# A change to a kernel

A Trainium2 kernel in raw Bass. Each change is traced through the code before it is run; then its result is given, and at the end why.

## The inputs

From the reference program:

~~~python
D_MODEL = 1024
BATCH = 1
SEQ = 256
DEPTH = 2
D_FF = 2816
EPS = 1e-6
FOURIER_GROUPS = 8
FOURIER_GROUP_DIM = 128
FOURIER_WIDTH = FOURIER_GROUPS * FOURIER_GROUP_DIM
DIL_PAIRS = ((128, 1), (512, 4), (2048, 16))
DIL_HEADS_PER_GROUP = 2
DIL_HEAD_DIM = 64
DIL_HEADS = DIL_HEADS_PER_GROUP * len(DIL_PAIRS)
DIL_WIDTH = DIL_HEADS * DIL_HEAD_DIM
DIL_OUT_WIDTH = DIL_HEADS_PER_GROUP * DIL_HEAD_DIM
DIFF_HEADS = 4
DIFF_HEAD_DIM = 64
DIFF_QK_WIDTH = DIFF_HEADS * 2 * DIFF_HEAD_DIM
DIFF_V_DIM = 2 * DIFF_HEAD_DIM
DIFF_V_WIDTH = DIFF_HEADS * DIFF_V_DIM
SUBLN_EPS = 1e-5
Q_BLOCK = 128
IN_WIDTH = FOURIER_WIDTH + 3 * DIL_WIDTH + 2 * DIFF_QK_WIDTH + DIFF_V_WIDTH
N_BRANCHES = 3
NUM_BUCKETS = 32
MAX_DISTANCE = 1024
N_BIAS_HEADS = DIL_HEADS + DIFF_HEADS
NEG_INF = -1e30
DEPTH_2 = 1
MOBA_HEADS = 8
MOBA_HEAD_DIM = 128
MOBA_WIDTH = MOBA_HEADS * MOBA_HEAD_DIM
MOBA_BLOCK = 256
MOBA_TOPK = 3
MOBA_QCHUNK = 32
ROPE_DIM = MOBA_HEAD_DIM // 4
ROPE_THETA = 500000.0
def setup_inputs(seed=0):
    out = dict(first_inputs(seed))
    for name, value in second_inputs(seed + 1).items():
        if name != "x":
            out[name + "_2"] = value
    return out
def setup_inputs(seed=0):
    import zlib
    import numpy as np
    out = dict(_drawn_inputs(seed))
    spreads = {}
    factors = {}
    for name, (base, spread) in spreads.items():
        noise = np.random.default_rng([zlib.crc32(name.encode()), seed]).standard_normal(out[name].shape)
        drawn = base * np.exp(spread * noise) if base else spread * noise
        out[name] = jnp.asarray(drawn.astype(out[name].dtype))
    for name, factor in factors.items():
        out[name] = (out[name] * factor).astype(out[name].dtype)
    return out
~~~

## The kernel

This version passes the check below. Parts that the changes do not touch are left out, as marked.

~~~python
import math
from contextlib import ExitStack
import concourse.bass as bass
from concourse import mybir
# ... lines 5 to 10 stand in the diff
P = 128
TOK = 256
TT = TOK // P
D = 1024
DC = D // P
LAYERS = 2
D_FF = 2816
FF_TILES = D_FF // P
# ... lines 19 to 24 stand in the diff
DIL_GROUPS, DIL_SLOTS, DH = 3, 2, 64
DIFF_HEADS = 4
BIAS_HEADS = DIL_GROUPS * DIL_SLOTS + DIFF_HEADS
BUCKETS, MAX_DISTANCE = 32, 1024
# ... lines 29 to 36 left out
MIX_TILES = -(-MIX_BLOCKS // TILE_BLOCKS)
# ... lines 38 to 42 left out
OUTS = DC // 2
# ... lines 44 to 46 left out
ROT = 32
ADA = 6 * DC
ADA_TILES = ADA * DC // TILE_BLOCKS
SEC_BLOCKS = 16 * DC + 8 * DC + (4 + 4 + 8 + 1) * DC + 8 * DC + DC * 4 * DC + DC * DC
SEC_TILES = ADA_TILES + -(-SEC_BLOCKS // TILE_BLOCKS)
DENSE_TILES = LAYERS * LAYER_TILES + SEC_TILES
# ... lines 53 to 58 stand in the diff
LP = LP_LAM + 4 * DH
# ... lines 60 to 66 stand in the diff
KONST = K_ROT + ROT
def build(nc, stream, experts, x_in, konst_in, layer_in, cols_in, relb_in, onehot_in, glaw_in,
          router_in, brouter_in, bout_in, bias_rows, out):
    with ExitStack() as ctx:
        def sb(name, shape, dt=F32):
            return ctx.enter_context(nc.sbuf_tensor(name, shape, dt))
        def sem(name):
# ... lines 74 to 83 stand in the diff
        cols = sb("cols", [P, COLS])
        glaw = sb("glaw", [RANK, 512])
        router = sb("router", [P, DC, EXPERTS])
        brouter = sb("brouter", [P, EXPERTS])
        bout = sb("bout", [EXPERTS, D])
# ... lines 89 to 99 stand in the diff
                v = v.rearrange("p (a b c) -> p a b c", b=shape[1], c=shape[2])
            return v
        bias = carve(0, BIAS_HEADS, TT, TOK)
        vecs = carve(5120, BIAS_HEADS, VEC)
        relb = carve(10240, BIAS_HEADS, P)
        onehot = carve(11520, 4, VEC)
        x_tok = carve(13568, TT, D)
# ... lines 107 to 131 left out
        gv = carve(11008, TT, D)
# ... lines 133 to 137 left out
        gtmp = carve(19200, GLA_HEADS * TOK)
        go = carve(4096, DC, TOK)
        merged2 = carve(0, DC, TOK)
        sg2 = carve(16128, 2, 2, TOK)
# ... lines 142 to 156 stand in the diff
        topw = small[:, 52:56]
        ident = konst[:, K_ID:K_ID + P]
# ... lines 159 to 165 stand in the diff
        dch = konst[:, K_DCH:K_DCH + 2 * P].rearrange("p (a b) -> p a b", b=P)
        cosT = konst[0:ROT, K_COS:K_COS + TOK]
        sinT = konst[0:ROT, K_SIN:K_SIN + TOK]
        rotT = konst[0:ROT, K_ROT:K_ROT + ROT]
        def level_mask(i):
            return konst[:, K_LEVEL + i * P:K_LEVEL + (i + 1) * P]
        ff_banks = (0, 1, 3, 0, 1)
        SSUM, DOWN = 2, 4
        tile_landed = [sem(f"tile_landed{i}") for i in range(RING)]
        tile_used = sem("tile_used")
        moe_landed = [sem(f"moe_landed{i}") for i in range(MOE_RING)]
        moe_used = sem("moe_used")
        konst_landed, x_landed, par_landed = sem("konst_landed"), sem("x_landed"), sem("par_landed")
        rel_landed = sem("rel_landed")
        xt_ready, xt_taken = sem("xt_ready"), sem("xt_taken")
        vec_ready, vec_taken = sem("vec_ready"), sem("vec_taken")
        rows_written, bias_landed = sem("rows_written"), sem("bias_landed")
        x_ready = sem("x_ready")
        sq_ready, ssum_ready, std_ready, h_ready = (
            sem("sq_ready"), sem("ssum_ready"), sem("std_ready"), sem("h_ready"))
        gu_ready, silu_ready, act_ready = sem("gu_ready"), sem("silu_ready"), sem("act_ready")
        proj_ready, proj_taken = sem("proj_ready"), sem("proj_taken")
        logits_ready, scores_made, max_ready = sem("logits_ready"), sem("scores_made"), sem("max_ready")
        exp_ready, probs_ready = sem("exp_ready"), sem("probs_ready")
        pt_ready, pt_taken = sem("pt_ready"), sem("pt_taken")
        o_ready, o_taken = sem("o_ready"), sem("o_taken")
        osq_ready, ossum_ready, ostd_ready, yc_ready = (
            sem("osq_ready"), sem("ossum_ready"), sem("ostd_ready"), sem("yc_ready"))
        lamdot_ready, lamexp_ready = sem("lamdot_ready"), sem("lamexp_ready")
        dft1_ready, dft1_taken = sem("dft1_ready"), sem("dft1_taken")
        dft2_ready, dft2_taken = sem("dft2_ready"), sem("dft2_taken")
        gates_ready, sig_ready, ys_ready, merged_ready = (
            sem("gates_ready"), sem("sig_ready"), sem("ys_ready"), sem("merged_ready"))
        out_ready = sem("out_ready")
        cact_ready, ada_ready, mod_ready = sem("cact_ready"), sem("ada_ready"), sem("mod_ready")
        rot_ready, rot_taken, roped = sem("rot_ready"), sem("rot_taken"), sem("roped")
        z_ready, zb_ready, sp_ready = sem("z_ready"), sem("zb_ready"), sem("sp_ready")
        diff_ready, decay_ready, k_decayed = sem("diff_ready"), sem("decay_ready"), sem("k_decayed")
        qk_decayed = sem("qk_decayed")
        lev_ready, lev_taken, added, scores_done = (
            sem("lev_ready"), sem("lev_taken"), sem("added"), sem("scores_done"))
        go_ready, go_taken, gla_ready = sem("go_ready"), sem("go_taken"), sem("gla_ready")
# ... lines 208 to 226 stand in the diff
                self.taken = 0
            def take(self, k=1):
                t, b = divmod(self.n, TILE_BLOCKS)
                if b == 0:
                    self.pe.wait_ge(tile_landed[t % RING], (self.l * GROUPS + t // RING + 1) * 16)
                assert b + k <= TILE_BLOCKS
                self.n += k
                self.taken = k
                return ring[:, t % RING, b * P:(b + k) * P]
            def used(self, mm):
                start = self.n - self.taken
# ... lines 238 to 243 stand in the diff
            sp.dma_start(x_tok[:, :, :], x_in.rearrange("(t p) d -> p t d", p=P)).then_inc(x_landed, 16)
            for s in range(RING):
                sp.dma_start(ring[:, s, :], stream[s]).then_inc(tile_landed[s], 16)
            whole = DENSE_TILES // RING
            with sp.Fori(1, whole) as g:
                for s in range(RING):
                    sp.wait_ge(tile_used, g * RING + (s + 1 - RING))
                    sp.dma_start(ring[:, s, :], stream[g * RING + s]).then_inc(tile_landed[s], 16)
# ... lines 252 to 268 stand in the diff
        @block.gpsimd
        def _(pool):
            pool.dma_start(konst[:, :], konst_in).then_inc(konst_landed, 16)
            pool.dma_start(lp_all[:, :, :], layer_in).then_inc(par_landed, 16)
            pool.dma_start(cols[:, :], cols_in).then_inc(par_landed, 16)
# ... lines 274 to 278 left out
            pool.dma_start(bout[:, :], bout_in).then_inc(par_landed, 16)
# ... lines 280 to 286 left out
            for v in range(len(LEVELS) + 1):
# ... lines 288 to 290 left out
                pool.tensor_tensor(kd[:, :, :], gqk[:, GLA_HEADS:, :],
                                   expd.rearrange("p (h t) -> p h t", t=TOK), ALU.mult).then_inc(k_decayed, 1)
        @block.scalar
        def _(a):
            step = Steps(a, act_step)
            def norm(l, n, eps, scale=1.0 / D):
                a.wait_ge(x_ready, l * NORMS + n + 1)
                nc.scalar.activation(sq[:, :, :], x[:, :, :], ACT.Square).then_inc(sq_ready, 1)
# ... lines 299 to 301 left out
            def ffn_tile(l, f, i, g=0):
                s = (i - 1) % 5
                a.wait_ge(gu_ready, l * (2 * FF_TILES) + g * 5 + (f * FF_TILES + i + 1))
# ... lines 305 to 312 left out
            for i in range(BIAS_HEADS):
                a.wait_ge(vec_ready, i + 1)
                nc.scalar.activation(vecs[:, i, :], ps[:, i % 4, :], ACT.Copy).then_inc(vec_taken, 1)
            nc.scalar.activation(small[:, 16:24], cols[:, C_X:C_X + DC], ACT.Silu).then_inc(cact_ready, 1)
            with a.Fori(0, LAYERS) as l:
# ... lines 318 to 322 left out
                def take_proj(r):
# ... lines 324 to 334 left out
                    nc.scalar.activation(dst, bank, ACT.Copy).then_inc(proj_taken, 1)
# ... lines 336 to 349 left out
                def take_pt(u):
                    a.wait_ge(pt_ready, l * UNITS + u + 1)
                    n = 768 if u < DIL_UNITS else 256
                    nc.scalar.activation(PT[:, u % 2, 0:n], ps[:, 4:6, :].rearrange("p a b -> p (a b)")[:, 0:n],
                                         ACT.Copy).then_inc(pt_taken, 1)
                def take_o(i):
                    a.wait_ge(o_ready, l * 5 + i + 1)
                    if i == 0:
                        nc.scalar.activation(ob[:, :], ps[:, 6, 0:TOK], ACT.Copy).then_inc(o_taken, 1)
                    else:
                        hh = i - 1
                        nc.scalar.activation(oc[:, hh, :], ps[:, 7 - hh % 2, 0:TOK], ACT.Copy).then_inc(o_taken, 1)
# ... lines 362 to 373 left out
                nc.scalar.activation(sq[:, 0:4, :], oc[:, :, :], ACT.Square).then_inc(osq_ready, 1)
# ... lines 375 to 379 left out
                for g in range(FOURIER_GROUPS):
                    a.wait_ge(dft1_ready, l * FOURIER_GROUPS + g + 1)
                    nc.scalar.activation(dft1[:, g % 2, :], ps[:, g % 2, :], ACT.Copy).then_inc(dft1_taken, 1)
# ... lines 383 to 424 left out
            for u in range(HEADS + 2):
                if u < HEADS:
                    exps2(u)
                if 1 <= u <= HEADS:
                    a.wait_ge(pt_ready, U0 + u)
                    nc.scalar.activation(mPT[:, (u - 1) % 2, :], ps[:, 4, 0:384], ACT.Copy).then_inc(pt_taken, 1)
                if u >= 2:
                    a.wait_ge(o_ready, LAYERS * 5 + u - 1)
                    nc.scalar.activation(oa[:, u - 2, :], ps[:, 6 + u % 2, 0:TOK], ACT.Copy).then_inc(o_taken, 1)
# ... lines 434 to 445 left out
            for i in range(OUTS):
                a.wait_ge(go_ready, i + 1)
                nc.scalar.activation(go[:, 2 * i:2 * i + 2, :], ps[:, 4 + i, :].rearrange("p (a b) -> p a b", b=TOK),
                                     ACT.Copy).then_inc(go_taken, 1)
            a.wait_ge(go_taken, OUTS)
            nc.scalar.activation(sq[:, :, :], go[:, :, :], ACT.Square).then_inc(osq_ready, 1)
# ... lines 452 to 454 left out
            for m in range(DC):
# ... lines 456 to 458 left out
                for j in range(2):
                    c = C_BMERGE + j * DC + m
                    e = nc.scalar.activation(sg2[:, m % 2, j, :], ps[:, 2 + 2 * (m % 2), j * TOK:(j + 1) * TOK], ACT.Sigmoid,
                                             bias=cols[:, c:c + 1])
                e.then_inc(sig_ready, 1)
            norm(LAYERS, 2, EPS2)
            for t in range(TT):
# ... lines 466 to 475 stand in the diff
                a.wait_ge(ytok_ready, i + 1)
                nc.scalar.activation(y_tok[:, t, half * 256:half * 256 + 256], ps[:, i % 4, 0:256],
                                     ACT.Copy).then_inc(ytok_taken, 1)
        @block.vector
        def _(v):
            step = Steps(v, dve_step)
            def add_level(i):
                for t in range(TT):
# ... lines 484 to 488 left out
                    nc.vector.tensor_tensor(dst, sc, mask, ALU.mult).then_inc(lev_taken, 1)
# ... lines 490 to 505 left out
            def ffn_tile(l, f, i, g=0):
                s = (i - 1) % 5
                v.wait_ge(silu_ready, l * (2 * FF_TILES) + g * 5 + (f * FF_TILES + i + 1))
                nc.vector.tensor_tensor(act[:, s, :], silu[:, s, :], ps[:, ff_banks[s], TOK:2 * TOK],
                                        ALU.mult).then_inc(act_ready, 1)
            def ffn(l, f):
# ... lines 512 to 516 left out
                v.wait_ge(tile_used, l * LAYER_TILES + (FFN2 if f else 0) + FF_TILES)
# ... lines 518 to 528 left out
            first_k = step.k
            with v.Fori(0, LAYERS) as l:
# ... lines 531 to 545 left out
                def scores(u):
# ... lines 547 to 550 left out
                    if u < DIL_UNITS:
                        slot, qt = divmod(u, TT)
# ... lines 553 to 560 left out
                    nc.vector.scalar_tensor_tensor(out=dst, in0=lo, scalar=DH ** -0.5, in1=bi, op0=ALU.mult,
                                                   op1=ALU.add).then_inc(scores_made, 1)
# ... lines 563 to 595 left out
                for m in range(DC):
# ... lines 597 to 602 left out
                    nc.vector.tensor_tensor(merged[:, m, :], sg[:, m % 2, 0, :], sg[:, m % 2, 2, :], ALU.add).then_inc(merged_ready, 1)
# ... lines 604 to 613 left out
            norm(LAYERS, 0, cols[:, C_GFIN:C_GFIN + DC], out=x).then_inc(x_ready, 1)
# ... lines 615 to 625 left out
            for i in range(HEADS):
# ... lines 627 to 632 left out
                nc.vector.tensor_tensor(qs, qs, rt, ALU.add).then_inc(roped, 1)
                v.wait_ge(roped, i + 1)
            U0 = LAYERS * UNITS
            for u in range(HEADS + 1):
                if u < HEADS:
# ... lines 638 to 640 left out
                    nc.vector.scalar_tensor_tensor(out=mS[:, u % 2, :], in0=ps[:, u % 2, 0:384], scalar=P ** -0.5, in1=causal,
                                                   op0=ALU.mult, op1=ALU.add).then_inc(scores_made, 1)
# ... lines 643 to 645 left out
                    nc.vector.tensor_reduce(small[:, c + 1:c + 2], mS[:, u % 2, 128:384], AX.X, ALU.max, negate=True).then_inc(max_ready, 1)
                if u >= 1:
# ... lines 648 to 652 left out
                    nc.vector.tensor_scalar(mS[:, w % 2, 128:384], mS[:, w % 2, 128:384], small[:, 25 + c:26 + c], None, ALU.mult).then_inc(probs_ready, 1)
# ... lines 654 to 664 left out
            for i, s in enumerate((P,) + LEVELS):
# ... lines 666 to 672 left out
                nc.vector.tensor_tensor(gv_[:, :, 1, :], bv[:, :, 1, :], ref, ALU.subtract).then_inc(diff_ready, 1)
# ... lines 674 to 676 left out
                nc.vector.tensor_tensor(qd[:, :, :], gqk[:, 0:GLA_HEADS, :], expd.rearrange("p (h t) -> p h t", t=TOK), ALU.mult).then_inc(qk_decayed, 1)
# ... lines 678 to 690 left out
            nc.vector.tensor_tensor(go[:, :, :], go[:, :, :], gr[:, :, :], ALU.mult).then_inc(gla_ready, 1)
            for m in range(DC):
# ... lines 693 to 696 left out
                nc.vector.tensor_tensor(merged2[:, m, :], sg2[:, m % 2, 0, :], sg2[:, m % 2, 1, :], ALU.add).then_inc(merged_ready, 1)
# ... lines 698 to 708 left out
            for t in range(TT):
                step(nc.vector.tensor_tensor(lgt[:, t, :], ps[:, 3, t * EXPERTS:(t + 1) * EXPERTS], brouter[:, :], ALU.add))
                step(nc.vector.max(top8, lgt[:, t, :]))
                step(nc.vector.max_index(topi, top8, lgt[:, t, :]))
                step(nc.vector.tensor_copy(topf, topi[:, 0:TOPK]))
                nc.vector.tensor_scalar(small[:, 56:57], top8[:, 0:1], -1.0, None, ALU.mult).then_inc(top_ready, 1)
                v.wait_ge(topexp_ready, t + 1)
# ... lines 716 to 752 stand in the diff
            norm(LAYERS, 3, cols[:, C_NF:C_NF + DC]).then_inc(h_ready, 1)
        @block.tensor
        def _(pe):
            mm_ = nc.tensor.matmul
            def sums(l, n, tiles=0):
                pe.wait_ge(sq_ready, l * NORMS + n + 1)
                for c in range(DC):
                    mm = mm_(ps[:, SSUM, 0:TOK], ones, sq[:, c, :], start=c == 0, stop=c == DC - 1)
                    if c == 0 and tiles:
                        mm.then_inc(tile_used, tiles)
                mm.then_inc(ssum_ready, 1)
            def ffn_in(l, f, t0, i, g=0):
                s = (i - 1) % 5
# ... lines 766 to 773 stand in the diff
                        mm = mm_(ps[:, ff_banks[s], half * TOK:(half + 1) * TOK], slot[:, b:b + P], h[:, c, :],
                                 start=c == 0, stop=c == DC - 1)
                mm.then_inc(gu_ready, 1)
            def ffn_down(l, f, t0, i, g=0):
                s = (i - 1) % 5
                slot = ring[:, (t0 + i) % RING, :]
                pe.wait_ge(act_ready, l * (2 * FF_TILES) + g * 5 + (f * FF_TILES + i + 1))
                for m in range(DC):
                    b = (2 * DC + m) * P
                    mm = mm_(ps[:, DOWN + m // 2, m % 2 * TOK:(m % 2 + 1) * TOK], slot[:, b:b + P], act[:, s, :],
# ... lines 784 to 829 left out
            with pe.Fori(0, LAYERS) as l:
# ... lines 831 to 942 left out
                last = MIX0 + MIX_TILES
# ... lines 944 to 972 left out
            for i in range(HEADS):
# ... lines 974 to 976 left out
                mm_(ps[0:ROT, 4 + i % 2, :], rotT, mqk[0:ROT, 2 * i:2 * i + 2, :], start=True, stop=True).then_inc(rot_ready, 1)
            pe.wait_ge(roped, HEADS)
            U0 = LAYERS * UNITS
            for u in range(HEADS + 2):
                if u < HEADS:
# ... lines 982 to 985 left out
                    mm_(ps[:, u % 2, P:3 * P], q[:, P:TOK], k, start=True, stop=True).then_inc(logits_ready, 1)
# ... lines 987 to 993 left out
                if u >= 2:
# ... lines 995 to 1002 left out
                    mm_(ps[:, 6 + hd % 2, P:TOK], vs[1], pt[:, 2 * P:3 * P], start=False, stop=True).then_inc(o_ready, 1)
# ... lines 1004 to 1052 left out
            for m in range(DC):
# ... lines 1054 to 1062 left out
                for c in range(DC):
                    mm = w.used(mm_(ps[:, b0 + 1, TOK:2 * TOK], w.take(), go[:, c, :], start=c == 0, stop=c == DC - 1))
                mm.then_inc(ys_ready, 1)
            pe.wait_ge(merged_ready, LAYERS * DC + DC)
            out_proj(w, merged2)
            sums(LAYERS, 2, 1)
            pe.wait_ge(h_ready, LAYERS * NORMS + 2)
            for t in range(TT):
# ... lines 1071 to 1118 stand in the diff
                t, half = divmod(i, OUTS)
                if i >= 4:
                    pe.wait_ge(ytok_taken, i - 3)
                for c in range(2):
                    mm = nc.tensor.transpose(ps[:, i % 4, c * P:(c + 1) * P], h[:, 2 * half + c, t * P:(t + 1) * P], ident)
                mm.then_inc(ytok_ready, 1)
def constants():
    k = np.zeros((P, KONST), np.float32)
    k[:, K_ID:K_ID + P] = np.eye(P)
    k[:, K_ONES:K_ONES + TOK] = 1.0
    r = np.arange(P)
    tri = np.where(r[None, :] <= r[:, None], 0.0, NEG)
    k[:, K_CAUSAL:K_CAUSAL + 384] = np.concatenate([tri, np.zeros((P, P)), tri], 1)
    for i, s in enumerate(LEVELS):
# ... lines 1133 to 1139 stand in the diff
    k[:, K_DSEQ:K_DSEQ + 2 * VEC] = seq.reshape(TT, P, VEC).transpose(1, 0, 2).reshape(P, -1)
    ang = 2 * np.pi * np.outer(r, r) / P
    k[:, K_DCH:K_DCH + 2 * P] = np.concatenate([np.cos(ang), -np.sin(ang)], 1) / math.sqrt(P)
    half = ROT // 2
    freq = np.float32(500000.0) ** (-np.arange(half, dtype=np.float32) * np.float32(2.0) / np.float32(ROT))
    a = (np.arange(TOK, dtype=np.float32)[:, None] * freq[None, :]).T
    k[0:ROT, K_COS:K_COS + TOK] = np.cos(np.concatenate([a, a]))
    k[0:ROT, K_SIN:K_SIN + TOK] = np.sin(np.concatenate([a, a]))
    for i in range(half):
# ... lines 1149 to 1151 left out
def bucket_tables():
    rel = np.arange(VEC) - (TOK - 1)
    half = BUCKETS // 2
# ... lines 1155 to 1171 left out
def by_input(w, n):
    k, cols = w.shape
# ... lines 1174 to 1188 left out
def lay_out(i):
# ... lines 1190 to 1206 left out
    blocks.append(np.concatenate([by_output(w).reshape(DC, DC, P, P) for w in (ga, gb, i["w_o_moba_2"][0], i["w_o_gla_2"][0])], 1).reshape(-1, P, P))
# ... lines 1208 to 1210 left out
    experts = np.empty((EXPERTS, DC, P, 3, DC, P), np.float32)
    for half in range(2):
# ... lines 1213 to 1222 left out
    cols = np.concatenate([columns(i[n]) for n in ("c_2", "g_final", "b_ada_2", "norm1_w_2", "gla_gate_b_2", "gla_norm_w_2", "b_merge_2",
# ... lines 1224 to 1251 left out
~~~

## The check

Each version is built for the chip and then run in the instruction-level simulator with its race detector on. The run must end, and the outputs must be finite and agree with the reference within bounds. A version can fail by a data race, a semaphore race, a deadlock, NaN or inf, wrong values, a read of memory that it has not written, or a refusal by the build. The simulator fills memory that was never written with NaN and refuses most reads of bytes that still belong to an earlier tile.

## Change 1, to the kernel above

~~~diff
--- before.py
+++ after.py
@@ -5,6 +5,8 @@
 import numpy as np
 F32 = mybir.dt.float32
 U32 = mybir.dt.uint32
+I32 = mybir.dt.int32
+F32R = mybir.dt.float32r
 ALU = mybir.AluOpType
 ACT = mybir.ActivationFunctionType
 AX = mybir.AxisListType
@@ -19,6 +21,7 @@
 TILE_BLOCKS = 3 * DC
 TILE = TILE_BLOCKS * P
 RING = 5
+WORK, WORK2 = 16128, 4352
 EPS1, EPS2, SUBLN_EPS = 1e-6, 1e-5, 1e-5
 NEG = -1e30
 DIL_PAIRS = ((128, 1), (512, 4), (2048, 16))
@@ -53,6 +56,9 @@
 LEVELS = (64, 32, 16, 8, 4, 2, 1)
 EXPERTS, TOPK = 32, 4
 MOE_RING = DC
+UNIT, UNITS_E, W_UNITS = DC * P, 2 * DC, 4
+CAP = 64
+PASSES = TOK // CAP
 LAYER_STEPS, MOE_STEPS = 44, 4 * DC
 ALPHA, LIMIT = 1.702, 7.0
 LP_FFN1, LP_MIX, LP_FFN2, LP_BGATE, LP_SUBLN, LP_LAMI, LP_LAM = 0, 8, 16, 24, 48, 49, 51
@@ -60,7 +66,8 @@
 (C_X, C_GFIN, C_BADA, C_N1, C_GLAB, C_GLAN, C_BMERGE, C_N2, C_NF, C_BEXP) = (
     0, 8, 16, 64, 72, 76, 78, 94, 102, 110)
 COLS = C_BEXP + EXPERTS * 16
-K_ID, K_ONES, K_CAUSAL, K_LEVEL, K_IOTA, K_EPS = 0, 128, 384, 768, 768 + 8 * 128, 768 + 8 * 128 + 32
+K_ID, K_ONES, K_CAUSAL, K_LEVEL, K_IOTA = 0, 128, 384, 768, 768 + 8 * 128
+K_BEFORE, K_EPS = K_IOTA + CAP, K_IOTA + CAP + P
 K_DSEQ = K_EPS + 4
 K_DCH = K_DSEQ + 2 * VEC
 K_COS, K_SIN, K_ROT = K_DCH + 2 * P, K_DCH + 2 * P + TOK, K_DCH + 2 * P + 2 * TOK
@@ -74,10 +81,6 @@
             return ctx.enter_context(nc.semaphore(name))
         ring = sb("ring", [P, RING, TILE])
         x = sb("x", [P, DC, TOK])
-        h = sb("h", [P, DC, TOK])
-        sq = sb("sq", [P, DC, TOK])
-        std = sb("std", [P, 4 * TOK])
-        rstd = sb("rstd", [P, 4 * TOK])
         konst = sb("konst", [P, KONST])
         lp_all = sb("lp_all", [P, LAYERS, LP])
         lp = sb("lp", [P, LP])
@@ -89,11 +92,23 @@
         small = sb("small", [P, 64])
         mod = sb("mod", [P, ADA])
         modgain = sb("modgain", [P, 2 * DC])
-        work = sb("work", [P, 20480])
+        work = sb("work", [P, WORK])
+        with ExitStack() as dense:
+            def sb_dense(name, shape):
+                return dense.enter_context(nc.sbuf_tensor(name, shape, F32))
+            h = sb_dense("h", [P, DC, TOK])
+            sq = sb_dense("sq", [P, DC, TOK])
+            std = sb_dense("std", [P, 4 * TOK])
+            rstd = sb_dense("rstd", [P, 4 * TOK])
+            work2 = sb_dense("work2", [P, WORK2])
+        w_hi = [sb(f"w_hi{i}", [P, UNIT], F32R)[:, :] for i in range(W_UNITS)]
+        w_lo = [sb(f"w_lo{i}", [P, UNIT], F32R)[:, :] for i in range(W_UNITS)]
+        xg = sb("xg", [P, DC, 2, CAP], F32R)[:, :, :, :]
+        moe_work = sb("moe_work", [P, 12 * CAP + TOK + 4 * CAP])
         ps = ctx.enter_context(nc.psum_tensor("ps", [P, 8, 512], F32))
         def carve(at, *shape):
             n = math.prod(shape)
-            v = work[:, at:at + n]
+            v = work[:, at:at + n] if at < WORK else work2[:, at - WORK:at - WORK + n]
             if len(shape) == 2:
                 v = v.rearrange("p (a b) -> p a b", b=shape[1])
             if len(shape) == 3:
@@ -142,15 +157,27 @@
         moe_hi = carve(0, 3, TILE)
         wt = carve(9216, TT, EXPERTS)
         wtT = carve(9280, TOK)
-        wsel = carve(9536, 2, TOK)
-        wb = carve(10048, 2, TOK)
-        glu = carve(10560, 2, TOK)
-        sig = carve(11072, 2, TOK)
-        lin = carve(11584, 2, TOK)
-        eact = carve(12096, 2, TOK)
-        lgt = carve(12608, TT, EXPERTS)
-        eqs = carve(12672, TOPK, EXPERTS)
-        y_tok = carve(13056, TT, D)
+        sel = carve(9536, TT, EXPERTS)
+        rank = carve(9600, TT, EXPERTS)
+        lgt = carve(9664, TT, EXPERTS)
+        eqs = carve(9728, TOPK, EXPERTS)
+        sels = carve(9856, TOPK, EXPERTS)
+        fullest = carve(9984, 1)
+        flagf = carve(9988, PASSES + 1)
+        flags = carve(10000, PASSES + 1).bitcast(I32)
+        outd = carve(10016, D)
+        h_tok = carve(11040, TT, D)
+        y_tok = carve(13088, TT, D)
+        def carve_moe(at, *shape):
+            v = moe_work[:, at:at + math.prod(shape)]
+            return v.rearrange("p (a b) -> p a b", b=shape[-1]) if len(shape) == 2 else v
+        glu = carve_moe(0, 2, CAP)
+        sig = carve_moe(2 * CAP, 2, CAP)
+        lin = carve_moe(4 * CAP, 2, CAP)
+        eact = carve_moe(6 * CAP, 4, CAP)
+        place = carve_moe(10 * CAP, TT, CAP)
+        placeT = carve_moe(12 * CAP, TOK)
+        hid_lo = carve_moe(12 * CAP + TOK, 2 * 2 * CAP).rearrange("p (a b c) -> p a b c", b=2, c=CAP)
         top8 = small[:, 32:40]
         topi = small[:, 40:48].bitcast(U32)
         topf = small[:, 48:52]
@@ -159,7 +186,8 @@
         ones = konst[:, K_ONES:K_ONES + P]
         ones_tok = konst[:, K_ONES:K_ONES + TOK]
         causal = konst[:, K_CAUSAL:K_CAUSAL + 384]
-        iota = konst[:, K_IOTA:K_IOTA + EXPERTS]
+        iota = konst[:, K_IOTA:K_IOTA + CAP]
+        before = konst[:, K_BEFORE:K_BEFORE + P]
         eps_col = {EPS1: konst[:, K_EPS:K_EPS + 1], EPS2: konst[:, K_EPS + 1:K_EPS + 2]}
         one_col = konst[:, K_EPS + 2:K_EPS + 3]
         dseq = konst[:, K_DSEQ:K_DSEQ + 2 * VEC].rearrange("p (a b) -> p a b", b=VEC)
@@ -208,19 +236,26 @@
         route_ready, top_ready, topexp_ready, wt_ready = (
             sem("route_ready"), sem("top_ready"), sem("topexp_ready"), sem("wt_ready"))
         wtT_ready, wtT_taken = sem("wtT_ready"), sem("wtT_taken")
-        wsel_ready, wb_ready, wb_taken = sem("wsel_ready"), sem("wb_ready"), sem("wb_taken")
+        htok_ready, htok_taken = sem("htok_ready"), sem("htok_taken")
+        ranks_ready, flags_ready, bias_sums_ready = sem("ranks_ready"), sem("flags_ready"), sem("bias_sums_ready")
+        place_ready, xg_ready, xg_taken = sem("place_ready"), sem("xg_ready"), sem("xg_taken")
+        placeT_ready, placeT_taken = sem("placeT_ready"), sem("placeT_taken")
+        whi_ready, wlo_ready, xhi_ready = sem("whi_ready"), sem("wlo_ready"), sem("xhi_ready")
         hid_ready, glu_ready, esig_ready, eact_ready = (
             sem("hid_ready"), sem("glu_ready"), sem("esig_ready"), sem("eact_ready"))
+        eout_ready, eout_taken = sem("eout_ready"), sem("eout_taken")
+        scat_ready, scat_added, y_ready = sem("scat_ready"), sem("scat_added"), sem("y_ready")
+        yT_ready = sem("yT_ready")
         ytok_ready, ytok_taken, stored = (
             sem("ytok_ready"), sem("ytok_taken"), sem("stored"))
-        act_step, dve_step = sem("act_step"), sem("dve_step")
+        act_step, dve_step, moe_step = sem("act_step"), sem("dve_step"), sem("moe_step")
         class Steps:
-            def __init__(self, eng, signal):
-                self.eng, self.signal, self.base, self.k = eng, signal, 0, 0
+            def __init__(self, eng, sem):
+                self.eng, self.sem, self.base, self.k = eng, sem, 0, 0
             def __call__(self, ins):
-                ins.then_inc(self.signal, 1)
+                ins.then_inc(self.sem, 1)
                 self.k += 1
-                self.eng.wait_ge(self.signal, self.base + self.k)
+                self.eng.wait_ge(self.sem, self.base + self.k)
         class Blocks:
             def __init__(self, pe, l, tile):
                 self.pe, self.l, self.first, self.n = pe, l, tile * TILE_BLOCKS, tile * TILE_BLOCKS
@@ -238,6 +273,8 @@
                 if start % TILE_BLOCKS == 0 and start > self.first:
                     mm.then_inc(tile_used, 1)
                 return mm
+        def slot(j):
+            return ring[:, j, :] if j < RING else moe_hi[:, j - RING, :]
         block = ctx.enter_context(nc.Block())
         @block.sync
         def _(sp):
@@ -252,17 +289,24 @@
             for s in range(DENSE_TILES - whole * RING):
                 sp.wait_ge(tile_used, (whole - 1) * RING + s + 1)
                 sp.dma_start(ring[:, s, :], stream[whole * RING + s]).then_inc(tile_landed[s], 16)
-            def slot(j):
-                return ring[:, j, :] if j < RING else moe_hi[:, j - RING, :]
             sp.wait_ge(tile_used, DENSE_TILES)
             for j in range(MOE_RING):
                 if j == RING:
                     sp.wait_ge(x_ready, 1 + LAYERS * NORMS + 2)
                 sp.dma_start(slot(j), experts[j]).then_inc(moe_landed[j], 16)
-            with sp.Fori(1, EXPERTS) as e:
-                for j in range(MOE_RING):
-                    sp.wait_ge(moe_used, e * MOE_RING + (j + 1 - MOE_RING))
-                    sp.dma_start(slot(j), experts[e * MOE_RING + j]).then_inc(moe_landed[j], 16)
+            sp.wait_ge(flags_ready, 1)
+            with sp.Fori(0, PASSES) as p:
+                needed = sp.value_load(flags[0:1, bass.ds(p, 1)], min_val=0, max_val=1)
+                with sp.If(needed > 0):
+                    with sp.Fori(1, EXPERTS) as e:
+                        for j in range(MOE_RING):
+                            sp.wait_ge(moe_used, p * (EXPERTS * DC) + e * DC + (j + 1 - DC))
+                            sp.dma_start(slot(j), experts[e * DC + j]).then_inc(moe_landed[j], 16)
+                again = sp.value_load(flags[0:1, bass.ds(p + 1, 1)], min_val=0, max_val=1)
+                with sp.If(again > 0):
+                    for j in range(MOE_RING):
+                        sp.wait_ge(moe_used, p * (EXPERTS * DC) + (EXPERTS * DC - DC + j + 1))
+                        sp.dma_start(slot(j), experts[j]).then_inc(moe_landed[j], 16)
             sp.wait_ge(ytok_taken, 2 * OUTS)
             sp.dma_start(out.rearrange("(t p) d -> p t d", p=P), y_tok[:, :, :]).then_inc(stored, 16)
             sp.wait_ge(stored, 16)
@@ -466,10 +510,49 @@
                 a.wait_ge(top_ready, t + 1)
                 nc.scalar.activation(topw, top8[:, 0:TOPK], ACT.Exp, bias=small[:, 56:57],
                                      accum_out=small[:, 57:58]).then_inc(topexp_ready, 1)
-            with a.Fori(0, EXPERTS) as e:
+            for i in range(2 * TT):
+                a.wait_ge(htok_ready, i + 1)
+                nc.scalar.activation(h_tok[:, i // 2, i % 2 * 512:i % 2 * 512 + 512], ps[:, 4 + i, :], ACT.Copy).then_inc(htok_taken, 1)
+            def take_tokens(n):
+                a.wait_ge(xg_ready, n)
+                nc.scalar.activation(xg[:, :, 0, :], ps[:, 2, 0:DC * CAP].rearrange("p (a b) -> p a b", b=CAP), ACT.Copy).then_inc(xhi_ready, 1)
+            def round_weights(n, j, first=False):
+                a.wait_ge(moe_landed[j], n * 16 + 16)
+                for half in range(2):
+                    u = 2 * j + half
+                    if not first:
+                        a.wait_ge(hid_ready, n * UNITS_E + (u + 1 - W_UNITS))
+                    nc.scalar.activation(w_hi[u % W_UNITS], slot(j)[:, half * UNIT:(half + 1) * UNIT], ACT.Copy).then_inc(whi_ready, 1)
+            def expert_act(p, e, last):
+                n = p * EXPERTS + e
                 for j in range(DC):
-                    a.wait_ge(glu_ready, e * DC + j + 1)
+                    if j + 2 < DC:
+                        round_weights(n, j + 2)
+                    elif not last:
+                        round_weights(n + 1, j + 2 - DC)
+                    a.wait_ge(glu_ready, n * DC + (j + 1))
                     nc.scalar.activation(sig[:, j % 2, :], glu[:, j % 2, :], ACT.Sigmoid, scale=ALPHA).then_inc(esig_ready, 1)
+                    if j == 2:
+                        a.wait_ge(placeT_ready, n + 1)
+                        nc.scalar.activation(placeT[0:CAP, :], ps[0:CAP, 3, 0:TOK], ACT.Copy).then_inc(placeT_taken, 1)
+                    if j == DC - 2 and not last:
+                        take_tokens(n + 2)
+                for half in range(2):
+                    if half == 0:
+                        a.wait_ge(eout_ready, n + 1)
+                    else:
+                        a.wait_ge(moe_used, n * DC + DC)
+                    nc.scalar.activation(outd[0:CAP, half * 512:half * 512 + 512], ps[0:CAP, 4 + half, :], ACT.Copy).then_inc(eout_taken, 1)
+            a.wait_ge(flags_ready, 1)
+            with a.Fori(0, PASSES) as p:
+                needed = a.value_load(flags[0:1, bass.ds(p, 1)], min_val=0, max_val=1)
+                with a.If(needed > 0):
+                    for j in range(2):
+                        round_weights(p * EXPERTS, j, True)
+                    take_tokens(p * EXPERTS + 1)
+                    with a.Fori(0, EXPERTS - 1) as e:
+                        expert_act(p, e, False)
+                    expert_act(p, EXPERTS - 1, True)
             norm(LAYERS, 3, EPS2)
             for i in range(2 * OUTS):
                 t, half = divmod(i, OUTS)
@@ -716,37 +799,95 @@
                 step(nc.vector.reciprocal(small[:, 58:59], small[:, 57:58]))
                 step(nc.vector.tensor_scalar(topw, topw, small[:, 58:59], None, ALU.mult))
                 for k in range(TOPK):
-                    op = nc.vector.tensor_scalar(eqs[:, k, :], iota, topf[:, k:k + 1], topw[:, k:k + 1], ALU.is_equal, ALU.mult)
+                    nc.vector.tensor_scalar(sels[:, k, :], iota[:, 0:EXPERTS], topf[:, k:k + 1], None, ALU.is_equal)
+                    op = nc.vector.tensor_scalar(eqs[:, k, :], iota[:, 0:EXPERTS], topf[:, k:k + 1], topw[:, k:k + 1], ALU.is_equal, ALU.mult)
                 step(op)
+                nc.vector.tensor_tensor(sels[:, 0:2, :], sels[:, 0:2, :], sels[:, 2:4, :], ALU.add)
                 step(nc.vector.tensor_tensor(eqs[:, 0:2, :], eqs[:, 0:2, :], eqs[:, 2:4, :], ALU.add))
+                nc.vector.tensor_tensor(sel[:, t, :], sels[:, 0, :], sels[:, 1, :], ALU.add)
                 op = nc.vector.tensor_tensor(wt[:, t, :], eqs[:, 0, :], eqs[:, 1, :], ALU.add)
                 if t < TT - 1:
                     step(op)
             op.then_inc(wt_ready, 1)
+            v.wait_ge(ranks_ready, 1)
+            rank_ps = ps[:, 2, 0:TT * EXPERTS].rearrange("p (t e) -> p t e", e=EXPERTS)
+            step(nc.vector.scalar_tensor_tensor(out=rank[:, :, :], in0=rank_ps, scalar=float(CAP + 1), in1=sel[:, :, :], op0=ALU.add, op1=ALU.mult))
+            nc.vector.tensor_scalar(rank[:, :, :], rank[:, :, :], -1.0, None, ALU.add)
+            step(nc.vector.tensor_reduce(fullest[:, :], ps[:, 2, TT * EXPERTS:(TT + 1) * EXPERTS], AX.X, ALU.max))
+            step(nc.vector.tensor_scalar(flagf[:, :], iota[:, 0:PASSES + 1], float(CAP), fullest[:, 0:1], ALU.mult, ALU.is_lt))
+            nc.vector.tensor_copy(flags[:, :], flagf[:, :]).then_inc(flags_ready, 1)
             v.wait_ge(wtT_ready, 1)
             nc.vector.tensor_copy(wtT[0:EXPERTS, :], ps[0:EXPERTS, 3, 0:TOK]).then_inc(wtT_taken, 1)
-            v.wait_ge(wtT_taken, 1)
-            moe_base = step.base + step.k
-            first_k = step.k
-            with v.Fori(0, EXPERTS) as e:
-                step.base, step.k = moe_base + e * MOE_STEPS, 0
-                nc.vector.tensor_scalar(wsel[0:EXPERTS, 0, :], wtT[0:EXPERTS, :], ident[0:EXPERTS, bass.ds(e, 1)], None, ALU.mult).then_inc(wsel_ready, 1)
-                v.wait_ge(wb_ready, e + 1)
-                nc.vector.tensor_copy(wb[:, 0, :], ps[:, 3, 0:TOK]).then_inc(wb_taken, 1)
+            for i in range(2 * TT):
+                v.wait_ge(bias_sums_ready, i + 1)
+                op = nc.vector.tensor_copy(y_tok[:, i // 2, i % 2 * 512:i % 2 * 512 + 512], ps[:, 4 + i, :])
+            step(op)
+            moe = Steps(v, moe_step)
+            def find_places(e):
+                for t in range(TT):
+                    op = nc.vector.tensor_scalar(place[:, t, :], iota, rank[:, t, bass.ds(e, 1)], None, ALU.is_equal)
+                op.then_inc(place_ready, 1)
+            def split_weights(n, j):
+                for half in range(2):
+                    u = 2 * j + half
+                    v.wait_ge(whi_ready, n * UNITS_E + (u + 1))
+                    nc.vector.tensor_tensor(w_lo[u % W_UNITS], slot(j)[:, half * UNIT:(half + 1) * UNIT], w_hi[u % W_UNITS].bitcast(F32),
+                                            ALU.subtract).then_inc(wlo_ready, 1)
+            def split_tokens(n):
+                v.wait_ge(xhi_ready, n)
+                nc.vector.tensor_tensor(xg[:, :, 1, :], ps[:, 2, 0:DC * CAP].rearrange("p (a b) -> p a b", b=CAP), xg[:, :, 0, :].bitcast(F32),
+                                        ALU.subtract).then_inc(xg_taken, 1)
+            def expert_act(p, e, last):
+                n = p * EXPERTS + e
+                moe.base, moe.k = p * (EXPERTS * MOE_STEPS + 1) + e * MOE_STEPS + 1, 0
                 for j in range(DC):
-                    hid = ps[:, j % 2, :]
-                    v.wait_ge(hid_ready, e * DC + j + 1)
-                    nc.vector.tensor_scalar(glu[:, j % 2, :], hid[:, 0:TOK], cols[:, bass.ds(e * 16 + (C_BEXP + j), 1)], LIMIT, ALU.add, ALU.min).then_inc(glu_ready, 1)
-                    step(nc.vector.tensor_scalar(lin[:, j % 2, :], hid[:, TOK:2 * TOK], cols[:, bass.ds(e * 16 + (C_BEXP + DC + j), 1)], LIMIT, ALU.add, ALU.min))
-                    step(nc.vector.tensor_scalar(lin[:, j % 2, :], lin[:, j % 2, :], -LIMIT, 1.0, ALU.max, ALU.add))
-                    step(nc.vector.tensor_tensor(lin[:, j % 2, :], lin[:, j % 2, :], wb[:, 0, :], ALU.mult))
-                    v.wait_ge(glu_ready, e * DC + j + 1)
-                    step(nc.vector.tensor_tensor(lin[:, j % 2, :], lin[:, j % 2, :], glu[:, j % 2, :], ALU.mult))
-                    v.wait_ge(esig_ready, e * DC + j + 1)
-                    nc.vector.tensor_tensor(eact[:, j % 2, :], lin[:, j % 2, :], sig[:, j % 2, :], ALU.mult).then_inc(eact_ready, 1)
-                assert step.k == MOE_STEPS, step.k
-            step.base, step.k = moe_base + EXPERTS * MOE_STEPS, 0
-            v.wait_ge(moe_used, EXPERTS * DC)
+                    if j + 2 < DC:
+                        split_weights(n, j + 2)
+                    elif not last:
+                        split_weights(n + 1, j + 2 - DC)
+                    hid = ps[:, j % 2, 0:4 * CAP].rearrange("p (half part c) -> p half part c", half=2, part=2)
+                    by_lo = hid_lo[:, j % 2, :, :]
+                    act_out = eact[:, j % 4, :]
+                    v.wait_ge(hid_ready, n * UNITS_E + 2 * (j + 1))
+                    moe(nc.vector.tensor_copy(by_lo, hid[:, :, 1, :]))
+                    nc.vector.scalar_tensor_tensor(out=lin[:, j % 2, :], in0=hid[:, 1, 0, :], scalar=cols[:, bass.ds(e * 16 + (C_BEXP + DC + j), 1)],
+                                                   in1=by_lo[:, 1, :], op0=ALU.add, op1=ALU.add)
+                    moe(nc.vector.scalar_tensor_tensor(out=glu[:, j % 2, :], in0=hid[:, 0, 0, :], scalar=cols[:, bass.ds(e * 16 + (C_BEXP + j), 1)],
+                                                       in1=by_lo[:, 0, :], op0=ALU.add, op1=ALU.add))
+                    nc.vector.tensor_scalar(glu[:, j % 2, :], glu[:, j % 2, :], LIMIT, None, ALU.min).then_inc(glu_ready, 1)
+                    moe(nc.vector.tensor_scalar(lin[:, j % 2, :], lin[:, j % 2, :], LIMIT, -LIMIT, ALU.min, ALU.max))
+                    v.wait_ge(glu_ready, n * DC + (j + 1))
+                    moe(nc.vector.scalar_tensor_tensor(out=lin[:, j % 2, :], in0=lin[:, j % 2, :], scalar=1.0, in1=glu[:, j % 2, :], op0=ALU.add,
+                                                       op1=ALU.mult))
+                    v.wait_ge(esig_ready, n * DC + (j + 1))
+                    nc.vector.tensor_tensor(act_out, lin[:, j % 2, :], sig[:, j % 2, :], ALU.mult).then_inc(eact_ready, 1)
+                    if j == 4 and not last:
+                        v.wait_ge(placeT_ready, n + 1)
+                        find_places(e + 1)
+                    if j == DC - 2 and not last:
+                        split_tokens(n + 2)
+                assert moe.k == MOE_STEPS, moe.k
+                for r in range(2 * TT):
+                    t, half = divmod(r, 2)
+                    v.wait_ge(scat_ready, n * (2 * TT) + (r + 1))
+                    ys = y_tok[:, t, half * 512:half * 512 + 512]
+                    nc.vector.scalar_tensor_tensor(out=ys, in0=ps[:, 6 + r % 2, :], scalar=wt[:, t, bass.ds(e, 1)], in1=ys, op0=ALU.mult,
+                                                   op1=ALU.add).then_inc(scat_added, 1)
+            v.wait_ge(flags_ready, 1)
+            with v.Fori(0, PASSES) as p:
+                needed = v.value_load(flags[0:1, bass.ds(p, 1)], min_val=0, max_val=1)
+                with v.If(needed > 0):
+                    moe.base, moe.k = p * (EXPERTS * MOE_STEPS + 1), 0
+                    moe(nc.vector.tensor_scalar(rank[:, :, :], rank[:, :, :], -float(CAP), None, ALU.add))
+                    find_places(0)
+                    for j in range(2):
+                        split_weights(p * EXPERTS, j)
+                    split_tokens(p * EXPERTS + 1)
+                    with v.Fori(0, EXPERTS - 1) as e:
+                        expert_act(p, e, False)
+                    expert_act(p, EXPERTS - 1, True)
+            v.drain().then_inc(y_ready, 1)
+            v.wait_ge(yT_ready, 1)
             for c in range(DC):
                 op = add_gated(c, DOWN + c // 2, c % 2, 5)
             op.then_inc(x_ready, 1)
@@ -766,8 +907,6 @@
                 t = t0 + i
                 slot = ring[:, t % RING, :]
                 pe.wait_ge(tile_landed[t % RING], (l * GROUPS + g + t // RING + 1) * 16)
-                if i >= 2:
-                    pe.wait_ge(act_ready, l * (2 * FF_TILES) + g * 5 + (f * FF_TILES + i - 1))
                 for half in range(2):
                     for c in range(DC):
                         b = (half * DC + c) * P
@@ -1071,48 +1210,95 @@
                 for c in range(DC):
                     mm = mm_(ps[:, 3, t * EXPERTS:(t + 1) * EXPERTS], h[:, c, t * P:(t + 1) * P], router[:, c, :], start=c == 0, stop=c == DC - 1)
             mm.then_inc(route_ready, 1)
+            for i in range(2 * TT):
+                for c in range(4):
+                    mm = nc.tensor.transpose(ps[:, 4 + i, c * P:(c + 1) * P], h[:, i % 2 * 4 + c, i // 2 * P:(i // 2 + 1) * P], ident)
+                mm.then_inc(htok_ready, 1)
             pe.wait_ge(wt_ready, 1)
             for t in range(TT):
                 mm = nc.tensor.transpose(ps[0:EXPERTS, 3, t * P:(t + 1) * P], wt[:, t, :], ident)
             mm.then_inc(wtT_ready, 1)
+            for t in range(TT):
+                cols_t = slice(t * EXPERTS, (t + 1) * EXPERTS)
+                for k in range(t):
+                    mm_(ps[:, 2, cols_t], ones, sel[:, k, :], start=k == 0, stop=False)
+                mm_(ps[:, 2, cols_t], before, sel[:, t, :], start=t == 0, stop=True)
+            for t in range(TT):
+                mm = mm_(ps[:, 2, TT * EXPERTS:(TT + 1) * EXPERTS], ones, sel[:, t, :], start=t == 0, stop=t == TT - 1)
+            mm.then_inc(ranks_ready, 1)
             pe.wait_ge(wtT_taken, 1)
-            for m in range(DC):
-                mm_(ps[:, DOWN + m // 2, m % 2 * TOK:(m % 2 + 1) * TOK], bout[:, m * P:(m + 1) * P], wtT[0:EXPERTS, :],
-                    start=m % 2 == 0, stop=False, skip_group_check=True)
-            def slot(j):
-                return ring[:, j, :] if j < RING else moe_hi[:, j - RING, :]
-            def expert_in(e, j, first=False):
-                pe.wait_ge(moe_landed[j], (e + 1) * 16)
-                if j >= 2 or not first:
-                    pe.wait_ge(eact_ready, e * DC + (j - 1))
+            for i in range(2 * TT):
+                pe.wait_ge(htok_taken, i + 1)
+                mm_(ps[:, 4 + i, :], wtT[0:EXPERTS, i // 2 * P:(i // 2 + 1) * P], bout[:, i % 2 * 512:i % 2 * 512 + 512], start=True,
+                    stop=True).then_inc(bias_sums_ready, 1)
+            def gather(n):
+                pe.wait_ge(place_ready, n)
+                for c in range(DC):
+                    for t in range(TT):
+                        mm = mm_(ps[:, 2, c * CAP:(c + 1) * CAP], h_tok[:, t, c * P:(c + 1) * P], place[:, t, :], start=t == 0, stop=t == TT - 1)
+                mm.then_inc(xg_ready, 1)
+            def expert_in(p, n, j, first=False):
+                if j == 0:
+                    pe.wait_ge(xg_taken, n + 1)
+                if not first:
+                    pe.wait_ge(glu_ready, n * DC + (j - 1))
                 for half in range(2):
+                    u = 2 * j + half
+                    pe.wait_ge(wlo_ready, n * UNITS_E + (u + 1))
                     for c in range(DC):
-                        b = (half * DC + c) * P
-                        mm = mm_(ps[:, j % 2, half * TOK:(half + 1) * TOK], slot(j)[:, b:b + P], h[:, c, :], start=c == 0, stop=c == DC - 1)
-                mm.then_inc(hid_ready, 1)
-            def spread_weights(e, first=False):
-                pe.wait_ge(wsel_ready, e + 1)
-                mm_(ps[:, 3, 0:TOK], ones[0:EXPERTS, :], wsel[0:EXPERTS, 0, :], start=True, stop=True).then_inc(wb_ready, 1)
-            def expert_out(e, j, last=False):
-                pe.wait_ge(eact_ready, e * DC + j + 1)
-                for m in range(DC):
-                    b = (2 * DC + m) * P
-                    mm = mm_(ps[:, DOWN + m // 2, m % 2 * TOK:(m % 2 + 1) * TOK], slot(j)[:, b:b + P], eact[:, j % 2, :],
-                             start=False, stop=last, skip_group_check=True)
+                        for part in (w_hi, w_lo):
+                            mm = mm_(ps[:, j % 2, half * 2 * CAP:(half + 1) * 2 * CAP], part[u % W_UNITS][:, c * P:(c + 1) * P], xg[:, c, :, :],
+                                     start=c == 0 and part is w_hi, stop=c == DC - 1 and part is w_lo)
+                    mm.then_inc(hid_ready, 1)
+            def expert_out(n, j):
+                pe.wait_ge(eact_ready, n * DC + (j + 1))
+                for half in range(2):
+                    b = 2 * DC * P + half * 512
+                    mm = mm_(ps[0:CAP, 4 + half, :], eact[:, j % 4, :], slot(j)[:, b:b + 512], start=j == 0, stop=j == DC - 1)
+                    if j == DC - 1 and half == 0:
+                        mm.then_inc(eout_ready, 1)
                 mm.then_inc(moe_used, 1)
-            expert_in(0, 0, True)
-            with pe.Fori(0, EXPERTS - 1) as e:
-                spread_weights(e)
-                for j in range(DC - 1):
-                    expert_in(e, j + 1)
-                    expert_out(e, j)
-                expert_in(e + 1, 0)
-                expert_out(e, DC - 1)
-            spread_weights(EXPERTS - 1)
-            for j in range(DC):
-                if j < DC - 1:
-                    expert_in(EXPERTS - 1, j + 1)
-                expert_out(EXPERTS - 1, j, j == DC - 1)
+            def expert_mm(p, e, last):
+                n = p * EXPERTS + e
+                for j in range(DC):
+                    if j + 2 < DC:
+                        expert_in(p, n, j + 2)
+                    if j == 1:
+                        for t in range(TT):
+                            mm = nc.tensor.transpose(ps[0:CAP, 3, t * P:(t + 1) * P], place[:, t, :], ident)
+                        mm.then_inc(placeT_ready, 1)
+                    if j == DC - 2 and not last:
+                        gather(n + 2)
+                    if j == DC - 1 and not last:
+                        expert_in(p, n + 1, 0)
+                    expert_out(n, j)
+                if not last:
+                    expert_in(p, n + 1, 1)
+                pe.wait_ge(placeT_taken, n + 1)
+                for r in range(2 * TT):
+                    t, half = divmod(r, 2)
+                    if t == 0:
+                        pe.wait_ge(eout_taken, n * 2 + (half + 1))
+                    else:
+                        pe.wait_ge(scat_added, n * (2 * TT) + (r - 1))
+                    mm_(ps[:, 6 + r % 2, :], placeT[0:CAP, t * P:(t + 1) * P], outd[0:CAP, half * 512:half * 512 + 512], start=True,
+                        stop=True).then_inc(scat_ready, 1)
+            pe.wait_ge(flags_ready, 1)
+            with pe.Fori(0, PASSES) as p:
+                needed = pe.value_load(flags[0:1, bass.ds(p, 1)], min_val=0, max_val=1)
+                with pe.If(needed > 0):
+                    n = p * EXPERTS
+                    gather(n + 1)
+                    expert_in(p, n, 0, True)
+                    expert_in(p, n, 1, True)
+                    with pe.Fori(0, EXPERTS - 1) as e:
+                        expert_mm(p, e, False)
+                    expert_mm(p, EXPERTS - 1, True)
+            pe.wait_ge(y_ready, 1)
+            for c in range(DC):
+                for t in range(TT):
+                    mm = nc.tensor.transpose(ps[:, DOWN + c // 2, c % 2 * TOK + t * P:c % 2 * TOK + (t + 1) * P], y_tok[:, t, c * P:(c + 1) * P], ident)
+            mm.then_inc(yT_ready, 1)
             sums(LAYERS, 3)
             pe.wait_ge(h_ready, LAYERS * NORMS + 3)
             for i in range(2 * OUTS):
@@ -1133,7 +1319,8 @@
         j, q = r[:, None], r[None, :]
         k[:, K_LEVEL + i * P:K_LEVEL + (i + 1) * P] = (j // (2 * s) == q // (2 * s)) & (j % (2 * s) < s) & (q % (2 * s) >= s)
     k[:, K_LEVEL + 7 * P:K_LEVEL + 8 * P] = np.eye(P)
-    k[:, K_IOTA:K_IOTA + EXPERTS] = np.arange(EXPERTS)
+    k[:, K_IOTA:K_IOTA + CAP] = np.arange(CAP)
+    k[:, K_BEFORE:K_BEFORE + P] = r[:, None] < r[None, :]
     k[:, K_EPS:K_EPS + 3] = (EPS1, EPS2, 1.0)
     ang = 2 * np.pi * np.outer(np.arange(TOK), np.arange(TOK)) / TOK
     seq = np.concatenate([np.cos(ang), np.sin(ang)], 1) / math.sqrt(TOK)
~~~

### Trace

1. The diff, hunk by hunk.
- dtypes I32 and F32R.
- `WORK, WORK2 = 16128, 4352`; `CAP = 64`, `PASSES = 4`, `W_UNITS = 4`; the iota widened to 64 columns and a `before` matrix added to konst.
- `h`, `sq`, `std`, `rstd`, `work2` in a closed `ExitStack`, then `w_hi`, `w_lo`, `xg`, `moe_work` in the freed bytes.
- new carves, semaphores and `moe_step`; `slot(j)` hoisted; `Steps` parameter renamed.
- SP: flag-controlled passes. ACT: h_tok copies, weight rounding, outd. DVE: ranks, flags, splits, scatter adds. PE: gather, f32r products, scatter, final transposes.
- PE `ffn_in`: the `act_ready` wait removed.
- constants: iota and `before`.

2. Space. The dense set is 8192 + 8192 + 4096 + 4096 + 17408 = 41984 bytes. The new set is 16384 + 16384 + 4096 + 5120 = 41984. The old `work` plus the four tensors was 106496; 64512 + 41984 is the same. Konst grows by 640 bytes. The printed buffers total about 205.4 KB against about 212,800 usable, more than 5 KiB clear.

3. Carves. `moe_hi` ends at 9216, wt 9280, wtT 9536, sel 9600, rank 9664, lgt 9728, eqs 9856, sels 9984, flagf 9988..9993, flags 10000..10005, outd 10016..11040, h_tok to 13088, y_tok to 15136. All are disjoint. `sg2` starts exactly at WORK and `gtmp` ends at 20224 of 20480. In moe_work, glu 0, sig 128, lin 256, eact 384..640, place 640..768, placeT 768..1024, hid_lo 1024..1280. Some older carves are left out, so whether one crosses 16128 cannot be read.

4. Do aliases collide at entry? `w_hi0/1` lie over `h`, `w_hi2/3` over `sq`. ACT writes them after `htok_ready` reaches 4, raised by PE transposes issued behind the router products and `sums(LAYERS, 2, 1)`. The Trainium skill (TensorE: Matmul & The Clock Gate) says MATMULs complete in program order, so every PE read of h and sq is over. `w_lo0/1` cover std and rstd, whose last readers precede h_ready. At exit, DVE drains into `y_ready`, PE transposes, DVE raises `x_ready`, and only then are sq, std and h rewritten.

5. Ranks and flags. The exclusive count goes to (r+65)*sel-1: selected r+64, others -1. Pass 0 subtracts 64, giving r or -65; pass 1 gives r-64. Flags are 64p < fullest for p = 0..4; flag 0 is 1 and flag 4 is 0, since at most 256 tokens exist. Index p+1 = 4 stays inside five entries. Each engine using a flag waits `flags_ready`. The needed passes form a prefix, so the bases p*256 and p*1025 agree with the counts.

6. Unsynced DVE pairs: the rank `-1` op follows a step, and the later `step(tensor_reduce)` wait covers it. `sels` is read only after the `eqs` step behind it. `wt_ready` rides on an op after `sel`. The second read of rank is behind several waits.

7. PSUM at entry. Transposes fill banks 4..7, ACT takes each, and PE waits `htok_taken` i+1 before bias product i. Bank 3 passes from router logits to wtT after `wt_ready`. Bank 2 holds ranks and counts; the first gather waits `place_ready`, behind both DVE reads. PE makes ranks before waiting `wtT_taken`, while DVE waits ranks first: no cycle.

8. Steady state, expert n, j=0. ACT rounds units 4,5 after hid_ready 16n+1 and +2; PE had issued inputs 0 and 1. DVE splits, waits hid 16n+2, reads bank 0 three times, then raises glu_ready 8n+1. PE `expert_in(2)` waits exactly 8n+1 before rewriting bank 0. At j=1, PE transposes place after `expert_in(3)`; ACT takes it at j=2, DVE rewrites place at j=4 after `placeT_ready`.

9. j=6: ACT rounds (n+1, units 0,1) on hid 16n+13, +14, then after the sigmoid takes xg_ready n+2. PE gathers before `expert_out(6)`; xg's old contents were last read by `expert_in(7)` at j=5, ahead of the gather. DVE raises xg_taken n+2 after its own eact. j=7: PE `expert_in(n+1, 0)` needs xg_taken n+2, glu 8n+7 and wlo 16n+17, +18, all supplied without later PE work. Then `expert_out(7)`, `expert_in(n+1, 1)` on glu 8n+8. No wait closes a loop.

10. Could eact's four slots be overwritten early? DVE writes slot j after hid 2(j+1); `expert_in(j)` is issued behind `expert_out(j-3)`, so out(j-4) is done.

11. Scatter. Bank 4 is read by ACT on eout_ready while PE writes bank 5; bank 5 is read after moe_used 8n+8. PE waits eout_taken 2n+1, 2n+2, so the next expert's `start` is safe. r=2,3 wait scat_added 4n+1, 4n+2. At r=0 of the next expert no scat_added wait is printed; the `eact_ready` of n+1 comes after DVE's four adds for n in its strict queue, which settles that. outd is rewritten only after eout_ready n+2, behind the scatter.

12. SP and pass edge. Slot j reloads for e wait moe_used 256p+8e+j-7; the wrap load waits 256p+249+j. Each slot lands 32 times per pass, matching n*16+16. ACT ends an expert on moe_used 8n+8, so the `first=True` rounding overwrites nothing live. PE's `first` inputs come after every eact wait of the previous pass.

13. Operands. DVE ops take one PSUM tensor each, all PSUM writes are PE's, matmuls pair F32R with F32R, and outputs stay in one bank. The four hi/lo products are summed through parts 0 and 1. Down weights as rhs have ff on partitions and 1024 outputs contiguous. The formula (clamp(lin)+1)*min(glu)*sigmoid remains, weighted by wt at the scatter add; empty capacity slots give finite rows multiplied by zero. `moe.k` is 4*8 = 32.

14. The removed wait in `ffn_in`: act_ready base+i-1. Banks for i = 0..7 are 1,0,1,3,0,1,0,1: reuse can be two tiles back. Is tile i-2 read before `ffn_in(i)`? `ffn_down(i-2)` waits act_ready base+(i-2)+1, the same value. If the order is in(i+1), down(i), the removed wait was redundant. The calling loop is left out. The old expert code had the same redundant wait with visible order in(j+1), out(j), and the banks at distance two fit that lag. Under a lag of two it would be a race; no printed line shows that.

15. Hoisted `slot`: a hidden local of that name in an engine body would shadow it; the printed ones sit inside helpers.

16. Weighing: no printed line fails. The riskiest new access is PE rewriting an FFN bank, closed by `pe.wait_ge(act_ready, ... + i + 1)` in `ffn_down` if the lag is one; next are the w_hi writes over h, closed by `htok_ready`. A pass is forecast, the remaining doubt lying in the unseen loop and carves.

Verdict before the run: it passes the check (chance of passing: 75 in 100).

### Result

The version passed the check.

## Why change 1 passed

A near version was refused by the build:

~~~text
AssertionError: scalar_tensor_tensor: in0 and in1 cannot both be in PSUM; an instruction reads at most one non-scalar input from PSUM (copy one to SBUF first)
  line 1426, in kernel: build(nc, *args, rows, out)
  line 554, in build: @block.vector
  line 877, in _: expert_act(p, e, False)
  line 843, in expert_act: nc.vector.scalar_tensor_tensor(out=lin[:, j % 2, :], in0=lin_hid[:, 0:CAP], scalar=cols[:, bass.ds(e * 16 + (C_BEXP + DC + j), 1)],
~~~

From that version to this one (the hunks that bear on the fault; 5 others are left out):

~~~diff
--- before.py
+++ after.py
@@ -57,8 +57,8 @@
 EXPERTS, TOPK = 32, 4
 MOE_RING = DC
-UNIT, UNITS_E = DC * P, 2 * DC
+UNIT, UNITS_E, W_UNITS = DC * P, 2 * DC, 4
 CAP = 64
 PASSES = TOK // CAP
-LAYER_STEPS, MOE_STEPS = 44, 3 * DC
+LAYER_STEPS, MOE_STEPS = 44, 4 * DC
 ALPHA, LIMIT = 1.702, 7.0
 LP_FFN1, LP_MIX, LP_FFN2, LP_BGATE, LP_SUBLN, LP_LAMI, LP_LAM = 0, 8, 16, 24, 48, 49, 51
@@ -162,13 +169,14 @@
         h_tok = carve(11040, TT, D)
         y_tok = carve(13088, TT, D)
-        w_hi = [t[:, 4 * i:4 * i + 4, :].rearrange("p a b -> p (a b)").bitcast(F32R) for t in (sq, h) for i in range(2)]
-        w_lo = [t.bitcast(F32R) for t in (std[:, :], rstd[:, :], carve(WORK, UNIT), carve(WORK + UNIT, UNIT))]
-        xg = carve(WORK + 2 * UNIT, DC, 2, CAP).bitcast(F32R)
-        glu = carve(WORK + 3 * UNIT, 2, CAP)
-        sig = carve(WORK + 3 * UNIT + 2 * CAP, 2, CAP)
-        lin = carve(WORK + 3 * UNIT + 4 * CAP, 2, CAP)
-        eact = carve(WORK + 3 * UNIT + 6 * CAP, 4, CAP)
-        place = carve(WORK + 3 * UNIT + 10 * CAP, TT, CAP)
-        placeT = carve(WORK + 3 * UNIT + 12 * CAP, TOK)
+        def carve_moe(at, *shape):
+            v = moe_work[:, at:at + math.prod(shape)]
+            return v.rearrange("p (a b) -> p a b", b=shape[-1]) if len(shape) == 2 else v
+        glu = carve_moe(0, 2, CAP)
+        sig = carve_moe(2 * CAP, 2, CAP)
+        lin = carve_moe(4 * CAP, 2, CAP)
+        eact = carve_moe(6 * CAP, 4, CAP)
+        place = carve_moe(10 * CAP, TT, CAP)
+        placeT = carve_moe(12 * CAP, TOK)
+        hid_lo = carve_moe(12 * CAP + TOK, 2 * 2 * CAP).rearrange("p (a b c) -> p a b c", b=2, c=CAP)
         top8 = small[:, 32:40]
         topi = small[:, 40:48].bitcast(U32)
@@ -838,11 +846,13 @@
                     elif not last:
                         split_weights(n + 1, j + 2 - DC)
-                    lin_hid, glu_hid = ps[:, j % 2, 2 * CAP:4 * CAP], ps[:, j % 2, 0:2 * CAP]
+                    hid = ps[:, j % 2, 0:4 * CAP].rearrange("p (half part c) -> p half part c", half=2, part=2)
+                    by_lo = hid_lo[:, j % 2, :, :]
                     act_out = eact[:, j % 4, :]
                     v.wait_ge(hid_ready, n * UNITS_E + 2 * (j + 1))
-                    nc.vector.scalar_tensor_tensor(out=lin[:, j % 2, :], in0=lin_hid[:, 0:CAP], scalar=cols[:, bass.ds(e * 16 + (C_BEXP + DC + j), 1)],
-                                                   in1=lin_hid[:, CAP:2 * CAP], op0=ALU.add, op1=ALU.add)
-                    moe(nc.vector.scalar_tensor_tensor(out=glu[:, j % 2, :], in0=glu_hid[:, 0:CAP], scalar=cols[:, bass.ds(e * 16 + (C_BEXP + j), 1)],
-                                                       in1=glu_hid[:, CAP:2 * CAP], op0=ALU.add, op1=ALU.add))
+                    moe(nc.vector.tensor_copy(by_lo, hid[:, :, 1, :]))
+                    nc.vector.scalar_tensor_tensor(out=lin[:, j % 2, :], in0=hid[:, 1, 0, :], scalar=cols[:, bass.ds(e * 16 + (C_BEXP + DC + j), 1)],
+                                                   in1=by_lo[:, 1, :], op0=ALU.add, op1=ALU.add)
+                    moe(nc.vector.scalar_tensor_tensor(out=glu[:, j % 2, :], in0=hid[:, 0, 0, :], scalar=cols[:, bass.ds(e * 16 + (C_BEXP + j), 1)],
+                                                       in1=by_lo[:, 0, :], op0=ALU.add, op1=ALU.add))
                     nc.vector.tensor_scalar(glu[:, j % 2, :], glu[:, j % 2, :], LIMIT, None, ALU.min).then_inc(glu_ready, 1)
                     moe(nc.vector.tensor_scalar(lin[:, j % 2, :], lin[:, j % 2, :], LIMIT, -LIMIT, ALU.min, ALU.max))
~~~

The easiest break was recombining the high and low products. For one half, `hid[:, half, 0, :]` and `hid[:, half, 1, :]` both lie in PSUM bank `j % 2`, and their sum needs both. The near version gave them to one `scalar_tensor_tensor` as `in0=lin_hid[:, 0:CAP]` and `in1=lin_hid[:, CAP:2 * CAP]`. The build stopped there: "in0 and in1 cannot both be in PSUM". The rule comes from that message and from the Trainium skill (PSUM — Partial Sum Buffer), which adds that the chip would read the second input as zeros without an error, so the low part would be lost silently.

In this version `moe(nc.vector.tensor_copy(by_lo, hid[:, :, 1, :]))` first moves both low parts to `hid_lo` in SBUF. Its `moe` wait comes before the two instructions that read `by_lo`, so each has one PSUM tensor, and `scalar=cols[...]` is in SBUF. The extra step makes four per `j`, 32 in all, matching `MOE_STEPS` = `4 * DC`.

All three PSUM reads precede the `glu_ready` increment that `expert_in` waits for before it rewrites the bank. `hid_lo` takes floats 1024 to 1280, exactly the end of `moe_work`.

The trace in hindsight. The forecast was right. Step 13 decided it with "DVE ops take one PSUM tensor each", though briefly; steps 8 to 12 closed the waits around the new pipeline. Step 14 rested on the left-out loop that calls `ffn_in` and `ffn_down`, and step 3 left open whether an unseen carve crosses `WORK`. The pass finds no error from either on the simulated run, and none from the unprinted lines. It settles nothing about the chip.

To carry over. When a change splits a product into parts that are summed from PSUM, check that each Vector instruction takes at most one tensor input from PSUM, and that the added copy to SBUF is waited for and counted in any step constant.
